# A change to a kernel

A Trainium2 kernel in Tile for eight cores. Each change is traced through the code before it is run; then its result is given, and at the end why.

## The inputs

From the reference program:

~~~python
D_MODEL = 1024
BATCH = 1
SEQ = 512
DEPTH = 2
N_MIXERS = 2
N_A = (DEPTH + 1) // 2
N_B = DEPTH // 2
HG_EXPAND = 128
HG_HEADS = D_MODEL // 128
HG_FDIM = HG_HEADS * HG_EXPAND
HG_VDIM = D_MODEL // HG_HEADS
HG_CHUNK = 64
FOX_HEAD_DIM = 64
FOX_HEADS = D_MODEL // FOX_HEAD_DIM
FOX_BLOCK = 128
D_FF = 4 * D_MODEL
N_MOD = 6
EPS = 1e-6
kernel_name = "hybrid_hgrn2_fox_adaln_block"
_drawn_inputs = setup_float32
def setup_float32(seed: int = 0) -> dict:
    key = jax.random.key(0)
    ks = jax.random.split(key, 20)
    D, F = D_MODEL, HG_FDIM
    nrm = jax.random.normal
    return {
        "x": nrm(ks[0], (BATCH, SEQ, D), jnp.float32),
        "c": nrm(ks[1], (BATCH, D), jnp.float32),
        "w_mod": nrm(ks[2], (DEPTH, D, N_MOD * D), jnp.float32) * (0.5 * D ** -0.5),
        "b_mod": nrm(ks[3], (DEPTH, N_MOD * D), jnp.float32) * 0.02,
        "norm1_w": 1.0 + 0.05 * nrm(ks[4], (DEPTH, D), jnp.float32),
        "norm2_w": 1.0 + 0.05 * nrm(ks[5], (DEPTH, D), jnp.float32),
        "hg_w_in": nrm(ks[6], (N_A, D, 2 * F + 2 * D), jnp.float32) * D ** -0.5,
        "hg_w_out": nrm(ks[7], (N_A, D, D), jnp.float32) * D ** -0.5,
        "hg_lb": 0.5 * nrm(ks[8], (DEPTH + 1, F), jnp.float32),
        "hg_gn_w": 1.0 + 0.05 * nrm(ks[9], (N_A, HG_VDIM), jnp.float32),
        "fox_w_in": nrm(ks[10], (N_B, D, 4 * D + FOX_HEADS), jnp.float32) * D ** -0.5,
        "fox_b_f": jax.random.uniform(ks[11], (N_B, FOX_HEADS), jnp.float32, 1.0, 4.0),
        "fox_qn_w": 1.0 + 0.05 * nrm(ks[12], (N_B, FOX_HEAD_DIM), jnp.float32),
        "fox_kn_w": 1.0 + 0.05 * nrm(ks[13], (N_B, FOX_HEAD_DIM), jnp.float32),
        "fox_w_out": nrm(ks[14], (N_B, D, D), jnp.float32) * D ** -0.5,
        "mlp_w1": nrm(ks[15], (DEPTH, D, D_FF), jnp.float32) * D ** -0.5,
        "mlp_w2": nrm(ks[16], (DEPTH, D_FF, D), jnp.float32) * D_FF ** -0.5,
        "final_w": 1.0 + 0.05 * nrm(ks[17], (D,), jnp.float32),
    }
def setup_float32(seed=0):
    import zlib
    import numpy as np
    out = dict(_drawn_inputs(seed))
    spreads = {}
    factors = {'norm1_w': 3.949,
     'hg_lb': 8.0,
     'hg_gn_w': 4.854,
     'fox_qn_w': 21.494,
     'fox_kn_w': 8.0,
     'norm2_w': 4.5}
    for name, (base, spread) in spreads.items():
        noise = np.random.default_rng([zlib.crc32(name.encode()), seed]).standard_normal(out[name].shape)
        drawn = base * np.exp(spread * noise) if base else spread * noise
        out[name] = __import__('jax').numpy.asarray(drawn.astype(out[name].dtype))
    for name, factor in factors.items():
        out[name] = (out[name] * factor).astype(out[name].dtype)
    return out
def setup_inputs():
    return {k: jnp.asarray(v).astype(jnp.bfloat16) for k, v in setup_float32(0).items()}
~~~

## The kernel

This version passes the check below. Parts that the changes do not touch are left out, as marked.

~~~python
import numpy as np
import concourse.bass as bass
from concourse import mybir
AF = mybir.ActivationFunctionType
ALU = mybir.AluOpType
AX = mybir.AxisListType
BF = mybir.dt.bfloat16
F32 = mybir.dt.float32
G = [list(range(8))]
R8 = ("core_a", "core_b", "hbm")
EPS = 1e-6
D, S = 1024, 512
NH = 2
N = S // NH
NB = N // 128
def input_shard_spec():
    return {
        "x": (None, None, R8),
        "c": (None, R8),
        "w_mod": (None, R8, None),
        "hg_w_out": (None, None, R8),
        "hg_lb": (None, R8),
        "fox_b_f": (None, R8),
        "fox_w_out": (None, None, R8),
        "mlp_w1": (None, None, R8),
        "mlp_w2": (None, R8, None),
    }
# ... lines 28 to 45 left out
def kernel(tc, ins, outs):
    nc = tc.nc
    from contextlib import ExitStack
    es = ExitStack()
    with es:
        cp = es.enter_context(tc.tile_pool(name="cp", bufs=1))
        wk = es.enter_context(tc.tile_pool(name="wk", bufs=2))
        pp = es.enter_context(tc.tile_pool(name="pp", bufs=1, space=bass.MemoryType.PSUM))
        ET = mybir.EngineType
        with tc.manual_schedule(engines={ET.PE, ET.Activation, ET.DVE, ET.Pool, ET.SP}):
            _body(tc, nc, ins, outs, cp, wk, pp)
def _body(tc, nc, ins, outs, cp, wk, pp):
    import ml_dtypes
    C = _consts()
    V, SC, PE, PL = nc.vector, nc.scalar, nc.tensor, nc.gpsimd
    ctr = [0]
    def nm(p):
        ctr[0] += 1
        return f"{p}_{ctr[0]}"
    def sb(shape, dt=F32, name="t"):
        return cp.tile(shape, dt, name=nm(name))
    def wt(shape, dt=F32, tag="t", bufs=2):
        return wk.tile(shape, dt, name=nm(tag), tag=tag, bufs=bufs)
    def ps(tag="mm", bufs=4, shape=(128, 512), dt=F32):
        return pp.tile(list(shape), dt, name=nm(tag), tag=tag, bufs=bufs)
    def psb():
        return ps("mm", 2)
    def psf():
        return ps("fl", 1)
    def psa():
        return ps("at", 2)
    def pss():
        return ps("sm", 1)
    def pso():
        return ps("o", 2)
    def warm(n, alloc=psf):
        p = alloc()
        for _ in range(n):
            PE.matmul(p[:], lhsT=onesb[:, 0:128], rhs=onesb[:], start=True, stop=True)
# ... lines 85 to 89 left out
    def ld(out, in_):
        nc.sync.dma_start(out=out, in_=in_)
    def gate(ap):
        V.memset(ap, 0.0)
# ... lines 94 to 107 left out
    def load_hw(i):
        sec = (1, 0, 3, 2)[i]
        ld(hw[:, :, i * 128:(i + 1) * 128], hwd[:, :, bass.ds(pid_sp * 128 + sec * 1024, 128)])
# ... lines 111 to 126 left out
    AT = sb([128, 4, 128], BF, "AT")
    PL.memset(AT[:], 0.0)
    hbrow, mbrow0, mbrow1, fbrow = (sb([128, n], BF, "brow") for n in (512, 512, 512, 514))
    PL.memset(hbrow[:], 0.0)
    splts = [sb([128, NB, 128], BF, "spl") for _ in range(NH)]
    th = sb([128, 1], F32, "cth")
    SC.activation(th[:], c_col[:], AF.Tanh, scale=0.5)
    ch = sb([128, 1], F32, "ch")
    V.tensor_scalar(ch[:], th[:], 0.5, 0.5, op0=ALU.mult, op1=ALU.add)
    cact = sb([128, 1], BF, "cact")
    V.tensor_mul(cact[:], ch[:], c_col[:])
# ... lines 138 to 149 left out
    def open_exchanges(which, tiles, views=()):
        if "cm" in coll:
            coll["cm"].__exit__(None, None, None)
        if which is None:
            return
        coll["dst"] = {k: t[:] for k, t in tiles.items()}
        n = len(tiles)
        if views:
            for k, f in views.items():
                coll["dst"][k] = f(tiles)
        coll["cm"] = tc.collective(replica_groups=G, shared_outs=[t[:] for t in tiles.values()], sems=len(coll["dst"]), stream="x")
        coll["cc"] = coll["cm"].__enter__()
        coll["sem"] = dict(zip(coll["dst"], coll["cc"].sems))
    def send(key, src, a2a=False):
        cc, dst, sem = coll["cc"], coll["dst"][key], coll["sem"][key]
        if a2a:
            inc = cc.remote_dma_broadcast_einops(dst, src, remote_sem=sem, rearrange="R p S f -> S p R f")
        else:
            inc = cc.remote_dma_broadcast_einops(dst, src, remote_sem=sem, repeat="R p f -> S p R f")
        cc.wait_inc(sem, inc, acquire=[dst])
        return dst
    def big(tag):
        return wt([128, 8, N], BF, tag, 4)
    def small():
        return wt([128, 8, NB], F32, "sse", 12)
# ... lines 175 to 184 left out
    xsse = send("xss", xss[:])
    mod = [sb([128, 48], F32, "mod") for _ in range(2)]
    pmod_tile = [None]
    def mod_mm(l, a, b, p=None):
        o_ = a
        if p is None:
            p = pss()
            pmod_tile[0] = p
        else:
            o_ = 0
        for m in range(a, b):
            PE.matmul(p[:, m - o_:m - o_ + 1], lhsT=wmod[l][:, m * 128:(m + 1) * 128], rhs=cact[:], start=True, stop=True)
        return p[:, 0:b - o_]
    def mod_out(p):
        mine = sb([128, p.shape[1]], F32, "mmine")
        V.tensor_copy(mine[:], p)
        return mine[:]
    def mod_recv(l, a, b, every):
        msum = sb([128, b - a], F32, "msum")
        V.tensor_reduce(msum[:], every.rearrange("p r f -> p f r"), axis=AX.X, op=ALU.add)
        V.tensor_add(mod[l][:, a:b], msum[:], bmod[l][:, a:b])
    mev = send("mod0a", mod_out(mod_mm(0, 0, 16)))
    for t in (mbrow0, mbrow1, fbrow):
        PL.memset(t[:], 0.0)
# ... lines 209 to 225 left out
    ld(ho[:], ins["hg_w_out"][0].rearrange("(k p) c -> p k c", p=128))
    w1 = [sb([128, 8, 512], BF, "w1")]
    w2 = [sb([128, 4, 1024], BF, "w2") for _ in range(2)]
    ld(w1[0][:], ins["mlp_w1"][0].rearrange("(k p) c -> p k c", p=128))
    ld(w2[0][:], ins["mlp_w2"][0].rearrange("(k p) c -> p k c", p=128))
    ld(wmod[1][:], ins["w_mod"][1])
# ... lines 232 to 238 left out
    PE.matmul(p[:, 0:128], lhsT=rows[:], rhs=identb, start=True, stop=True)
    cols = sb([128, 128], F32, "cols")
    V.tensor_copy(cols[:], p[:, 0:128])
    bmod = [cols[:, 0:48], cols[:, 48:96]]
    n1w = [cols[:, 96:104], cols[:, 104:112]]
    n2w = [cols[:, 112:120], cols[:, 120:128]]
    p = pss()
    PE.matmul(p[:, 0:3], lhsT=lrow[:], rhs=identb[0:3, 0:3], start=True, stop=True)
# ... lines 247 to 257 left out
    oml = sb([128, 1], F32, "oml")
    V.tensor_scalar(oml[:], lb[:], -1.0, 1.0, op0=ALU.mult, op1=ALU.add)
    fb = sb([128, 1], F32, "fb")
    V.tensor_scalar(fb[:], oml[:], 0.5, None, op0=ALU.mult)
# ... lines 262 to 266 left out
    V.tensor_scalar(kb[:], oml[:], -0.25, None, op0=ALU.mult)
    warm(7, pso)
    def own(dst, src, k):
        tmp = sb([128, k, 8], F32, "owntmp")
        V.tensor_mul(tmp[:], src.rearrange("p (m k) -> p m k", k=8), oneh[:].unsqueeze(1).to_broadcast([128, k, 8]))
        V.tensor_reduce(dst, tmp[:], axis=AX.X, op=ALU.add)
    def split_cols(rc, nb):
        hl = wt([128, 2, nb], BF, f"hl{nb}")
        V.tensor_copy(hl[:, 0, :], rc)
        V.tensor_sub(hl[:, 1, :], rc, hl[:, 0, :])
        return hl
    def bcast_cols(p2, hl, nb):
        for b in range(nb):
            for i in range(2):
                PE.matmul(p2[:, b * 128:(b + 1) * 128], lhsT=hl[:, i, b:b + 1].to_broadcast([128, 128]), rhs=identb, start=(i == 0), stop=(i == 1))
    def stats_0(sse, nb=NB):
        ss = wt([128, nb], F32, f"ss{nb}")
        V.tensor_reduce(ss[:], sse.rearrange("p r b -> p b r"), axis=AX.X, op=ALU.add)
        var = wt([128, nb], F32, f"var{nb}")
        V.tensor_scalar(var[:], ss[:], 1.0 / D, EPS, op0=ALU.mult, op1=ALU.add)
        r = wt([128, nb], F32, f"rs{nb}")
        PL.tensor_tensor(r[:], var[:], pwr[:, 0:nb], op=ALU.pow)
        return var, r, nb
    def stats_1(a):
        var, r, nb = a
        sd = wt([128, nb], BF, f"sd{nb}")
        V.tensor_mul(sd[:], var[:], r[:])
        return r, sd, split_cols(r[:], nb)
    def stats_a(sse, nb=NB):
        return stats_1(stats_0(sse, nb))
    def stats_act(sse, nb=NB, split=True):
        ss = wt([128, nb], F32, f"ss{nb}")
        V.tensor_reduce(ss[:], sse.rearrange("p r b -> p b r"), axis=AX.X, op=ALU.add)
        lv = wt([128, nb], F32, f"var{nb}")
        SC.activation(lv[:], ss[:], AF.Ln, bias=epscol[:], scale=1.0 / D)
        r = wt([128, nb], F32, f"rs{nb}")
        SC.activation(r[:], lv[:], AF.Exp, scale=-0.5)
        sd = wt([128, nb], BF, f"sd{nb}")
        SC.activation(sd[:], lv[:], AF.Exp, scale=0.5)
        return r, sd, split_cols(r[:], nb) if split else None
    def stats_b(a, nb=NB, alloc=pss, act=True, rb=True):
# ... lines 308 to 312 left out
        for b in range(nb):
            PE.matmul(p[:, b * 128:(b + 1) * 128], lhsT=sd[:, b:b + 1].to_broadcast([128, 128]), rhs=identb, start=True, stop=True)
        std_row = wt([128, nb * 128], BF, f"std_row{nb}", 1 if nb == 4 else 2)
        if act:
            V.tensor_copy(std_row[:], p[:, 0:nb * 128])
        r_bc = wt([128, nb * 128], F32, f"r_bc{nb}", 1 if nb == 4 else 2)
        if act and rb:
            SC.activation(r_bc[:], p2[:, 0:nb * 128], AF.Copy)
        return dict(r=r[:], std_row=std_row, r_bc=r_bc, p=p, p2=p2)
    st0 = stats_0(xsse, 4)
    mod_recv(0, 0, 16, mev)
    A1 = sb([128, 8], F32, "A1")
    V.tensor_scalar(A1[:], mod[0][:, 8:16], 1.0, None, op0=ALU.add)
    V.tensor_mul(A1[:], A1[:], n1w[0])
    shb = {}
    def make_sh(l, i):
        t = sb([128, 8], BF, "shb")
        V.tensor_copy(t[:], mod[l][:, 24 * i:24 * i + 8])
        shb[l, i] = t
    for k in range(8):
        if k % 4 == 3:
# ... lines 334 to 338 left out
    st0 = stats_1(st0)
    def bias_cols(sh, w, chunks, ncol, rows=True):
        p = pss()
        for m in chunks:
            mw = min(128, ncol - m * 128)
            for k in range(8):
                PE.matmul(p[0:mw, m:m + 1], lhsT=w[:, k, m * 128:m * 128 + mw], rhs=sh[:, k:k + 1], start=(k == 0), stop=(k == 7))
        if not rows:
            bf = sb([128, 4], F32, "bcolf")
            V.tensor_copy(bf[:], p[:, 0:4])
            return bf
        bc = sb([128, 5], BF, "bcol")
        lo, hi = chunks[0], min(chunks[-1] + 1, 4)
        V.tensor_copy(bc[:, lo:hi], p[:, lo:hi])
        if chunks[-1] == 4:
            V.tensor_copy(bc[0:ncol - 512, 4:5], p[0:ncol - 512, 4:5])
        return bc
    def bias_rows(bc, r, chunks, ncol, act=False):
        p = pss()
        for m in chunks:
            if m < 4:
                PE.matmul(p[:, m * 128:(m + 1) * 128], lhsT=bc[:, m:m + 1].to_broadcast([128, 128]), rhs=identb, start=True, stop=True)
        lo, hi = chunks[0] * 128, min(chunks[-1] + 1, 4) * 128
        if act:
# ... lines 363 to 365 left out
        if chunks[-1] == 4:
            mw = ncol - 512
            p = psf()
            PE.matmul(p[0:1, 0:mw], lhsT=bc[0:mw, 4:5], rhs=identb[0:mw, 0:mw], start=True, stop=True)
            V.tensor_copy(r[0:1, 512:ncol], p[0:1, 0:mw])
    def mm8(p, w, c0, cn, xa):
        for k in range(8):
            PE.matmul(p, lhsT=w[:, k, c0:c0 + cn], rhs=xa[:, k, :], start=(k == 0), stop=False)
    def r1(p, c0, cn, brow, std_row):
        PE.matmul(p, lhsT=brow[:, c0:c0 + cn], rhs=std_row[:], start=False, stop=True)
    def mm8_tok(p, w, c0, cn, xa, b):
        for k in range(8):
            PE.matmul(p, lhsT=xa[:, k, b * 128:(b + 1) * 128], rhs=w[:, k, c0:c0 + cn], start=(k == 0), stop=False)
    def r1_tok(p, c0, cn, brow, std_row, b):
        PE.matmul(p, lhsT=std_row[:, b * 128:(b + 1) * 128], rhs=brow[:, c0:c0 + cn], start=False, stop=True)
    xa = xT
    pf = psb()
    def pfk(*ks):
        for k in ks:
            PE.matmul(pf[:], lhsT=hw[:, k, 0:128], rhs=xa[:, k, :], start=(k == 0), stop=False)
    pfk(0, 1)
    bc0 = bias_cols(shb[0, 0], hw, [0, 1], 512)
    pfk(2, 3, 4, 5, 6, 7)
    st = stats_b(st0, 4)
    r_bc, std_row, r = st["r_bc"], st["std_row"], st["r"]
    bias_rows(bc0, hbrow, [0, 1], 512)
    pq = psb()
    def pqk(*ks):
        for k in ks:
            PE.matmul(pq[:], lhsT=hw[:, k, 128:256], rhs=xa[:, k, :], start=(k == 0), stop=False)
    pqk(0, 1, 2, 3)
    r1(pf[:], 0, 128, hbrow, std_row)
    zf = sb([128, S], F32, "zf4")
    for h in range(NH):
        sl = slice(h * N, (h + 1) * N)
        V.tensor_mul(zf[:, sl], pf[:, sl], r_bc[:, sl])
        SC.activation(zf[:, sl], zf[:, sl], AF.Tanh, scale=0.5)
    bc1 = bias_cols(shb[0, 0], hw, [2, 3], 512)
    pqk(4, 5, 6, 7)
    bias_rows(bc1, hbrow, [2, 3], 512)
    r1(pq[:], 128, 128, hbrow, std_row)
    T = sb([128, S], F32, "T4")
    V.tensor_scalar(T[:], zf[:], fb[:], fa[:], op0=ALU.mult, op1=ALU.add)
    KLs = [wt([128, S], BF, "KL4", 8)]
    SC.activation(KLs[0][:], zf[:], AF.Identity, bias=ka[:], scale=kb[:])
# ... lines 411 to 416 left out
    def tview(t, b_):
        return t[:].rearrange("p (n two b) -> p n two b", two=2, b=b_)
    def grow(src, lev, side, tag, bufs):
        b_ = 1 << (lev - 1)
        n2 = S // (2 * b_)
        t3 = tots[lev - 1][:].rearrange("p (n two) -> p n two", two=2)
        dst = wt([128, S], BF, tag, bufs)
        V.tensor_mul(tview(dst, b_)[:, :, side, :], tview(src, b_)[:, :, side, :], t3[:, :, 1 - side:2 - side].to_broadcast([128, n2, b_]))
        SC.activation(tview(dst, b_)[:, :, 1 - side, :], tview(src, b_)[:, :, 1 - side, :], AF.Copy)
        return dst
    def klev():
        lev = len(KLs)
        if lev < 8:
            KLs.append(grow(KLs[-1], lev, 0, "KL4", 8))
# ... lines 431 to 439 left out
    for i in range(2):
        pv = psa()
        for b in range(2 * i, 2 * i + 2):
            mm8_tok(pv[:, (b % 2) * 128:(b % 2 + 1) * 128], hw, 384, 128, xa, b)
            r1_tok(pv[:, (b % 2) * 128:(b % 2 + 1) * 128], 384, 128, hbrow, std_row, b)
        pvs.append(pv)
    QR = wt([128, S], BF, "QR4", 3)
    V.scalar_tensor_tensor(QR[:], tq[:], 1.0, zq[:], op0=ALU.add, op1=ALU.mult)
    q2 = wt([128, S], BF, "QR4", 3)
    V.tensor_mul(q2[:], QR[:], T[:])
    pa = [psb() for _ in range(2)]
    pmod = mod_mm(0, 16, 48)
    pcol = pmod_tile[0][:, 64:75]
    PE.matmul(pcol, lhsT=rows2[:], rhs=identb[0:11, 0:11], start=True, stop=True)
    def diag(lev, q, k):
        for g in range(16):
            blk, i = g // 4, g % 4
            o_ = (blk % 2) * 192 + lev * 32
            PE.matmul(pa[blk // 2][32 * i:32 * i + 32, o_:o_ + 32], lhsT=k[:, g * 32:(g + 1) * 32], rhs=q[:, g * 32:(g + 1) * 32], start=True, stop=True, tile_position=(0, 32 * i))
    diag(0, QR, KLs[0])
    QR = q2
    p67 = pso()
    pg = psf()
    def pgk(k):
        PE.matmul(pg[:], lhsT=hw[:, k, 256:384], rhs=xa[:, k, :], start=(k == 0), stop=False)
    for lev in range(1, 8):
        nQ = grow(QR, lev, 1, "QR4", 3)
        klev()
        KL = KLs[lev - 1]
        if lev <= 5:
            diag(lev, QR, KL)
            pgk(lev - 1)
        elif lev == 6:
            for g in range(8):
                o_ = (g // 2) * 32
                PE.matmul(p67[64 * (g % 2):64 * (g % 2) + 32, o_:o_ + 32], lhsT=KL[:, g * 64:g * 64 + 32], rhs=QR[:, g * 64 + 32:g * 64 + 64], start=True, stop=True, tile_position=(0, 64 * (g % 2)))
        else:
            for g in range(4):
                PE.matmul(p67[0:64, 128 + g * 64:192 + g * 64], lhsT=KL[:, g * 128:g * 128 + 64], rhs=QR[:, g * 128 + 64:g * 128 + 128], start=True, stop=True)
        QR = nQ
    KL = KLs[7]
    tot = tots[7]
    bl = lambda t, i: t[:, i * 128:(i + 1) * 128]
    q3 = sb([128, 128], BF, "q3")
    PL.tensor_scalar(q3[:], bl(QR, 3), tot[:, 2:3], None, op0=ALU.mult)
    k0 = sb([128, 128], BF, "k0")
    PL.tensor_scalar(k0[:], bl(KL, 0), tot[:, 1:2], None, op0=ALU.mult)
    px = pso()
    for i in range(2):
        PE.matmul(bl(px, i), lhsT=bl(KL, 2 * i), rhs=bl(QR, 2 * i + 1), start=True, stop=True)
    pgk(5)
    pgk(6)
    for i in range(2):
        SC.activation(AT[64 * i:64 * i + 32, :, 64 * i + 32:64 * i + 64], p67[64 * i:64 * i + 32, 0:128].rearrange("p (b t) -> p b t", b=4), AF.Copy)
    SC.activation(AT[0:64, :, 64:128], p67[0:64, 128:384].rearrange("p (b t) -> p b t", b=4), AF.Copy)
    x01 = sb([128, 2, 128], BF, "x01")
    def put_v(b):
        SC.activation(v[:, b, :], pvs[b // 2][:, (b % 2) * 128:(b % 2 + 1) * 128], AF.Copy, scale=r[:, b:b + 1])
    put_v(0)
    put_v(1)
    SC.activation(x01[:], px[:, 0:256].rearrange("p (i t) -> p i t", i=2), AF.Copy)
    put_v(2)
    put_v(3)
    am = sb([128, 4, 6, 32], F32, "am")
    a32 = sb([128, 4, 32], BF, "a32")
    zg = sb([128, S], BF, "zg4")
    tg = sb([128, S], BF, "tg4")
    gatet = sb([128, S], BF, "gate4")
    half = lambda t, h: t[:, h * N:(h + 1) * N]
    def fine_mask(i):
        V.tensor_mul(am[:, 2 * i:2 * i + 2, :, :], pa[i][:, 0:384].rearrange("p (b l t) -> p b l t", b=2, l=6), maskb.unsqueeze(1).to_broadcast([128, 2, 6, 32]))
    def fine_sum(i):
        with nc.allow_low_precision(reason="one level is nonzero per entry"):
            V.tensor_reduce(a32[:, 2 * i:2 * i + 2, :], am[:, 2 * i:2 * i + 2, :, :].rearrange("p b l t -> p b t l"), axis=AX.X, op=ALU.add)
    def fine_put(i):
        for j in range(4):
            sl = slice(32 * j, 32 * j + 32)
            V.tensor_copy(AT[sl, 2 * i:2 * i + 2, sl], a32[sl, 2 * i:2 * i + 2, :])
    def gate_z(h):
        V.tensor_mul(half(zg, h), half(pg, h), half(r_bc, h))
        SC.activation(half(tg, h), half(zg, h), AF.Tanh, scale=0.5)
    po = [None] * NH
    o = [None] * NH
    def out_blocks(h):
        po[h] = pso()
        for b in range(2):
            blk = 2 * h + b
            mm = [(v[:, blk, :], AT[:, blk, :])]
            if b == 1:
                mm.append((v[:, blk - 1, :], x01[:, h, :]))
            if h == 1:
                mm += [(v[:, i, :], xh[:, i, b * 128:(b + 1) * 128]) for i in range(2)]
            for i, (l_, r_) in enumerate(mm):
                PE.matmul(bl(po[h], b), lhsT=l_, rhs=r_, start=(i == 0), stop=(i == len(mm) - 1))
        sq = wt([128, N], BF, "sq")
        SC.activation(sq[:], po[h][:, 0:N], AF.Square)
        return sq
    def out_stat(sq):
        pm = pss()
        for b in range(NB):
            PE.matmul(pm[:, b:b + 1], lhsT=bl(sq, b), rhs=onesb[:, 0:1], start=True, stop=True)
        ms = wt([128, NB], F32, "oms")
        V.tensor_scalar(ms[:], pm[:, 0:NB], 1.0 / 128.0, EPS, op0=ALU.mult, op1=ALU.add)
        rso = wt([128, NB], F32, "rso")
        PL.tensor_tensor(rso[:], ms[:], pwr[:, 0:NB], op=ALU.pow)
        return rso
    def out_bc(rso):
        hl = split_cols(rso[:], NB)
        pb = psa()
        bcast_cols(pb, hl, NB)
        return pb
    def out_send(h, pb):
        gg = wt([128, N], F32, "gg")
        V.scalar_tensor_tensor(gg[:], pb[:, 0:N], gnh[:], half(gatet, h), op0=ALU.mult, op1=ALU.mult)
        o2 = wt([128, N], BF, "o2")
        V.tensor_mul(o2[:], po[h][:, 0:N], gg[:])
        o[h] = send(f"o{h}", o2[:])
    def gate_t(h):
        V.scalar_tensor_tensor(half(gatet, h), half(tg, h), 1.0, half(zg, h), op0=ALU.add, op1=ALU.mult)
    fine_mask(0)
    fine_sum(0)
    fine_put(0)
    fine_mask(1)
    ph = psa()
    for i, kk in enumerate((k0[:], bl(KL, 1))):
        for j, qq in enumerate((bl(QR, 2), q3[:])):
            PE.matmul(bl(ph, 2 * i + j), lhsT=kk, rhs=qq, start=True, stop=True)
    xh = sb([128, 2, 256], BF, "xh")
    SC.activation(xh[:], ph[:].rearrange("p (i t) -> p i t", i=2), AF.Copy)
    sq0 = out_blocks(0)
    pgk(7)
    r1(pg[:], 256, 128, hbrow, std_row)
    fine_sum(1)
    fine_put(1)
    mine0 = mod_out(pmod)
    cols2 = sb([128, 11], F32, "cols2")
    V.tensor_copy(cols2[:], pcol)
    mev = send("mod0b", mine0)
    rso0 = out_stat(sq0)
    gate_z(0)
    sq1 = out_blocks(1)
    pmod1 = psb()
    mod_mm(1, 0, 16, pmod1)
    gate_z(1)
    rso1 = out_stat(sq1)
    mod_mm(1, 16, 32, pmod1)
    gnh = sb([128, 1], F32, "gnh")
    V.tensor_scalar(gnh[:], cols2[:, 8:9], 0.5, None, op0=ALU.mult)
    pb0 = out_bc(rso0)
    gate_t(0)
    mod_mm(1, 32, 48, pmod1)
    pb1 = out_bc(rso1)
    out_send(0, pb0)
    gate_t(1)
    out_send(1, pb1)
    mod_recv(0, 16, 48, mev)
    make_sh(0, 1)
    qncol = sb([128, 1], F32, "qncol")
    V.tensor_scalar(qncol[:], cols2[:, 9:10], 0.125, None, op0=ALU.mult)
    kncol = cols2[:, 10:11]
    fw = wt([128, 8, 514], BF, "xf", 1)
    fwd = ins["fox_w_in"][0].rearrange("(k p) c -> p k c", p=128)
    causb = cst2[:, 0:128]
    bdb = cst2[:, 128:256]
    selb = cst2[:, 256:512].rearrange("p (h m) -> p h m", h=2)
    trif = sb([128, 128], F32, "trif")
    V.tensor_copy(trif[:], cst2[:, 512:640])
    onecol = sb([128, 1], F32, "onecol")
    V.memset(onecol[:], 1.0)
    def load_fw(i):
        sec = (0, 1, 3, 2)[i]
        gate(fw[0:1, 0, i * 128:i * 128 + 1])
        ld(fw[:, :, i * 128:(i + 1) * 128], fwd[:, :, bass.ds(pid_sp * 128 + sec * 1024, 128)])
    w1.append(wt([128, 8, 512], BF, "hw1", 1))
    mev1 = send("mod1", mod_out(pmod1[:, 0:48]))
    warm(7, psa)
    own_nw = sb([128, 4], F32, "own_nw")
    own(own_nw[:], cols[:, 96:128], 4)
    own_fw = sb([128, 1], F32, "own_fw")
    own(own_fw[:], cols2[:, 0:8], 1)
    dcat = sb([128, 2, 128], BF, "dcat")
    diagfw = dcat[:, 0, :]
    V.tensor_scalar(diagfw, identb, own_fw[:], None, op0=ALU.mult)
    PL.tensor_copy(dcat[:, 1, :], identb)
    gcat = sb([128, 2, 128], BF, "gcat")
    modo = [sb([128, 6], F32, "modo") for _ in range(2)]
    Aown = {}
    def make_A(l, i, w):
        t = sb([128, 1], F32, "Aown")
        V.tensor_scalar(t[:], modo[l][:, 3 * i + 1:3 * i + 2], 1.0, None, op0=ALU.add)
        V.tensor_mul(t[:], t[:], w)
        Aown[l, i] = t
    own(modo[0][:], mod[0][:], 6)
    make_A(0, 1, own_nw[:, 2:3])
    xres = {h: xown[:, h * N:(h + 1) * N] for h in range(NH)}
    xe, sse, gr2s, recvs, r2s = {}, {}, {}, {}, {}
    def sumsq(x, h, alloc=pss):
        nb = 1 if h in ("q0", "q1") else NB
        if alloc is not pss:
            yield
        sq = wt([128, nb * 128], BF, "sq" if nb == NB else "sqq")
        SC.activation(sq[:], x, AF.Square)
        yield
        p = alloc()
        for b in range(nb):
            PE.matmul(p[:, b:b + 1], lhsT=sq[:, b * 128:(b + 1) * 128], rhs=onesb[:, 0:1], start=True, stop=True)
        ssp = wt([128, nb], F32, f"ssp{nb}")
        V.tensor_copy(ssp[:], p[:, 0:nb])
        sse[h] = send(f"t{h}", ssp[:])
    def send_x(h, A, alloc=pss):
        x = xres[h]
        xa = wt([128, N], BF, "xa")
        V.tensor_scalar(xa[:], x, A, None, op0=ALU.mult)
        xe[h] = send(f"x{h}", xa[:])
        yield from sumsq(x, h, alloc)
    def send_final(h):
        x = xa = xres[h]
        n = 128 if h in ("q0", "q1") else N
        yield
        p = pso()
        for b in range(n // 128):
            PE.matmul(p[:, b * 128:(b + 1) * 128], lhsT=xa[:, b * 128:(b + 1) * 128], rhs=diagfw, start=True, stop=True)
        xt = wt([128, n], BF, "xt" if n == N else "xtq")
        V.tensor_copy(xt[:], p[:, 0:n])
        xe[h] = send(f"x{h}", xt[:])
        yield from sumsq(x, h)
    def outproj(h, w, g, A, alloc=pso, split=False):
        p = alloc()
        for k in range(8):
            if split and k == 4:
                yield
            PE.matmul(p[:, 0:N], lhsT=w[:, k, :], rhs=o[h][:, k, :], start=(k == 0), stop=(k == 7))
        yield
        xn = wt([128, N], F32, "xn", 2)
        V.scalar_tensor_tensor(xn[:], p[:, 0:N], g, xres[h], op0=ALU.mult, op1=ALU.add)
        xres[h] = xn[:]
        yield from send_x(h, A)
    def mlpsum(h, A, alloc=pss):
        p = pso()
        n = 128 if h in ("q0", "q1") else N
        for k in range(8):
            PE.matmul(p[:, 0:n], lhsT=identb, rhs=recvs[h][:, k, :], start=(k == 0), stop=(k == 7))
        if alloc is not pss:
            yield
        y = wt([128, n], F32, "tf")
        V.tensor_mul(y[:], p[:, 0:n], gr2s[h])
        if alloc is not pss:
            yield
        xn = wt([128, n], F32, "xn2", 2) if A is not None else wt([128, n], BF, "xa" if n == N else "xaq")
        V.tensor_add(xn[:], y[:], xres[h])
        xres[h] = xn[:]
        if alloc is not pss:
            yield
        yield from (send_final(h) if A is None else send_x(h, A, alloc))
    def x_tokens(h):
        xb = wt([128, N], BF, "varrow")
        PL.tensor_copy(xb[:], xres[h])
        yield
        p = pso()
        for b in range(NB):
            PE.matmul(p[:, b * 256:(b + 1) * 256], lhsT=xb[:, b * 128:(b + 1) * 128], rhs=dcat[:].rearrange("p a b -> p (a b)"), start=True, stop=True)
        xT = wt([128, 512], F32, "ms", 1)
        SC.activation(xT[:], p[:], AF.Copy)
        r2s["x"] = xT[:].rearrange("p (b a f) -> p b a f", b=NB, a=2)
    def tok_sum(q, h):
        xT, r2, k_ = r2s["x"], r2s[h][:, q:q + 1], f"q{q}"
        pA, pB = pso(), psa()
        for i, p in ((1, pB), (0, pA)):
            for k in range(8):
                PE.matmul(p[:, 0:128], lhsT=recvs[k_][:, k, :], rhs=gcat[:, i, :], start=(k == 0), stop=(k == 7))
        xs = wt([128, N], F32, "zf")[:, 0:128]
        V.scalar_tensor_tensor(xs, pB[:, 0:128], r2, xT[:, q, 1, :], op0=ALU.mult, op1=ALU.add)
        sq = wt([128, N], BF, "sq")[:, 0:128]
        ssp = wt([128, 1], F32, "ssp1")
        SC.activation(sq, xs, AF.Square, accum_out=ssp[:])
        sse[k_] = send(f"t{k_}", ssp[:])
        xt = wt([128, 128], BF, "xtq")
        V.scalar_tensor_tensor(xt[:], pA[:, 0:128], r2, xT[:, q, 0, :], op0=ALU.mult, op1=ALU.add)
        xe[k_] = send(f"x{k_}", xt[:])
    def mlp(h, l, brow, g, alloc, early, quarters=False, banks=None):
        xa = xe[h]
        a2 = wt([128, 4, N], BF, "a2")
        pl = [alloc() for _ in range(2)] if banks is None else {}
        st, zt = {}, {}
        def z(m):
            if m % 2 == 0:
                zt[0] = wt([128, 512], BF, "ar")
            t = zt[0][:, (m % 2) * N:(m % 2 + 1) * N]
            V.scalar_tensor_tensor(t, st["std_row"][:], brow[:, m:m + 1], pl[m][:, 0:N], op0=ALU.mult, op1=ALU.add)
            V.scalar_tensor_tensor(a2[:, m, :], t, 0.0, t, op0=ALU.max, op1=ALU.mult)
        def up(m, ks=range(8)):
            if banks is not None:
                if ks[0] == 0:
                    pl[m] = banks[m]()
                for k in ks:
                    PE.matmul(pl[m][:, 0:N], lhsT=w1[l][:, k, m * 128:(m + 1) * 128], rhs=xa[:, k, :], start=(k == 0), stop=(k == 7))
                return
            for k in ks:
                PE.matmul(pl[m // 2][:, (m % 2) * N:(m % 2 + 1) * N], lhsT=w1[l][:, k, m * 128:(m + 1) * 128], rhs=xa[:, k, :], start=(k == 0 and m % 2 == 0), stop=False)
        def act(i):
            for j in range(2):
                m = 2 * i + j
                PE.matmul(pl[i][:, j * N:(j + 1) * N], lhsT=brow[:, m * 128:(m + 1) * 128], rhs=st["std_row"][:], start=False, stop=(j == 1))
            ar = wt([128, 512], BF, "ar")
            SC.activation(ar[:], pl[i][:], AF.Relu)
            V.tensor_mul(a2[:, 2 * i:2 * i + 2, :], ar[:], ar[:])
        up(0, range(4))
        yield "u0"
        sta = stats_act(sse[h], split=quarters) if l else stats_a(sse[h])
# ... lines 749 to 789 left out
        def make_gr2():
            V.scalar_tensor_tensor(gr2[:], st["r_bc"][:], g, st["r_bc"][:], op0=ALU.mult, op1=ALU.mult)
        part = wt([128, 8, N], BF, "part", 1)
        if quarters:
            tq = [slice(q * 128, (q + 1) * 128) for q in range(2)]
            pq_ = [part[:].rearrange("p r f -> p (r f)").rearrange("p (q r f) -> p q r f", q=2, r=8)[:, q] for q in range(2)]
            def down(p, q, m0, n, kk):
                for kh in (kk[:2], kk[2:]):
                    for j in range(n):
                        for k in kh:
                            PE.matmul(p[:, j * 128:(j + 1) * 128], lhsT=w2[l][:, k, (m0 + j) * 128:(m0 + j + 1) * 128], rhs=a2[:, k, tq[q]], start=(k == 0 and j == 0), stop=(k == 3 and j == n - 1))
            def dst(q, m0, n):
                return pq_[q][:, m0:m0 + n, :].rearrange("p r f -> p (r f)")
            pA, pB, pB2, pC = alloc(), psf(), psb(), psb()
            down(pA, 0, 0, 4, (0, 1))
            down(pB, 0, 4, 2, (0, 1))
# ... lines 806 to 828 left out
        def down(p, i, kk):
            for j in range(2):
                m = 2 * i + j
                for k in kk:
                    PE.matmul(p[:, j * N:(j + 1) * N], lhsT=w2[l][:, k, m * 128:(m + 1) * 128], rhs=a2[:, k, :], start=(k == 0 and j == 0), stop=(k == 3 and j == 1))
# ... lines 834 to 867 left out
    class fox_proj:
        def __init__(s, h, brow):
            s.h, s.brow, s.xa, s.t0 = h, brow, xe[h], h * N
        def v(s, b):
            if b == 0:
                s.pv = psb()
            for k in range(8):
                PE.matmul(s.pv[:, b * 130:b * 130 + 130], lhsT=s.xa[:, k, b * 128:(b + 1) * 128], rhs=fw[:, k, 384:514], start=(b == 0 and k == 0), stop=False)
        def st0(s):
            s.st = stats_0(sse[s.h])
        def k(s, a=0, b=8):
            if a == 0:
                s.pk = [psf() if s.h else psb(), None]
            for k in range(a, b):
                PE.matmul(s.pk[0][:, 0:N], lhsT=fw[:, k, 128:256], rhs=s.xa[:, k, :], start=(k == 0), stop=False)
        def st1(s):
            s.st = stats_1(s.st)
        def st1a(s):
            var, r, nb = s.st
            s.sd = wt([128, nb], BF, f"sd{nb}")
            V.tensor_mul(s.sd[:], var[:], r[:])
        def st1b(s):
            var, r, nb = s.st
            s.hl = wt([128, 2, nb], BF, f"hl{nb}")
            V.tensor_copy(s.hl[:, 0, :], r[:])
        def st1c(s):
            var, r, nb = s.st
            V.tensor_sub(s.hl[:, 1, :], r[:], s.hl[:, 0, :])
            s.st = (r, s.sd, s.hl)
        def st2(s, part=None):
            if part in (None, 0):
                st = stats_b(s.st, alloc=pso if s.h else pss, act=part is None)
                s.r_bc, s.std_row, s.r, s.sp_, s.p2 = st["r_bc"], st["std_row"], st["r"], st["p"], st["p2"]
            if part == 1:
                V.tensor_copy(s.std_row[:], s.sp_[:, 0:N])
            if part == 2:
                SC.activation(s.r_bc[:], s.p2[:, 0:N], AF.Copy)
        def zp(s):
            for b in range(NB):
                PE.matmul(s.pv[:, b * 130:b * 130 + 130], lhsT=s.std_row[:, b * 128:(b + 1) * 128], rhs=s.brow[:, 384:514], start=False, stop=(b == NB - 1))
            s.zz = wt([128, NB, 2], F32, "zz")
        def z(s):
            s.zp()
            s.zv(0)
            s.zv(1)
            s.za()
        def var(s):
            s.varrow = wt([128, N], BF, "varrow")
            V.tensor_mul(s.varrow[:], s.std_row[:], s.std_row[:])
        def zv(s, b):
            if 1:
                V.scalar_tensor_tensor(s.zz[:, b, :], s.pv[:, b * 130 + 128:b * 130 + 130], s.r[:, b:b + 1], bfbc[:], op0=ALU.mult, op1=ALU.add)
        def za(s, i=None):
            if i != 1:
                s.az = wt([128, NB, 2], F32, "az")
                V.scalar_tensor_tensor(s.az[:], s.zz[:], -1.0, s.zz[:], op0=ALU.mult, op1=ALU.max)
            if i != 0:
                V.tensor_scalar(s.zz[:], s.zz[:], 0.0, None, op0=ALU.min)
        def q(s, a=0, b=8):
            if a == 0:
                s.pk[1] = psb() if s.h else psa()
            for k in range(a, b):
                PE.matmul(s.pk[1][:, 0:N], lhsT=fw[:, k, 0:128], rhs=s.xa[:, k, :], start=(k == 0), stop=False)
        def kb(s, i=0):
            PE.matmul(s.pk[i][:, 0:N], lhsT=s.brow[:, 128 - 128 * i:256 - 128 * i], rhs=s.std_row[:], start=False, stop=True)
        def sq(s, i):
            if i == 0:
                s.sqt = wt([128, 512], BF, "osq4", 1)
            SC.activation(s.sqt[:, i * N:(i + 1) * N], s.pk[i][:, 0:N], AF.Square)
        def ls(s, i):
            if i == 0:
                SC.activation(s.az[:], s.az[:], AF.Exp, scale=-1.0)
            else:
                SC.activation(s.az[:], s.az[:], AF.Ln, bias=1.0)
        def vf(s):
            for b in range(NB):
                SC.activation(vF[:, s.h * NB + b, :].rearrange("p (h c) -> p h c", h=2)[:, :, 0:64], s.pv[:, b * 130:b * 130 + 128].rearrange("p (h c) -> p h c", h=2), AF.Copy, scale=s.r[:, b:b + 1])
# ... lines 945 to 957 left out
        def F2(s):
            s.pF = pss()
            PE.matmul(s.pF[:, 0:4], lhsT=trif[:], rhs=s.src[:, 0:4], start=True, stop=False)
            PE.matmul(s.pF[:, 0:4], lhsT=onecol[:].to_broadcast([128, 128]), rhs=s.src[:, 4:8], start=False, stop=True)
        def g(s, a, b):
            if a == 0:
                s.pg = pso()
            for k in range(a, b):
                PE.matmul(s.pg[:, 0:N], lhsT=fw[:, k, 256:384], rhs=s.xa[:, k, :], start=(k == 0), stop=False)
            if b == 8:
                r1(s.pg[:, 0:N], 256, 128, s.brow, s.std_row)
        def pm(s, i):
            sl = slice(i * N, (i + 1) * N)
            PE.matmul(s.pk[i][:, N:2 * N], lhsT=bdb, rhs=s.sqt[:, sl], start=True, stop=False)
            PE.matmul(s.pk[i][:, N:2 * N], lhsT=epsmat[:], rhs=s.varrow[:], start=False, stop=True)
        def ms(s, i, j=None):
            if i == 0 and j != 1:
                s.mst = wt([128, 512], F32, "ms", 1)
            sl = slice(i * N, (i + 1) * N)
            if j != 1:
                SC.activation(s.mst[:, sl], s.pk[i][:, N:2 * N], AF.Ln)
            if j != 0:
                SC.activation(s.mst[:, sl], s.mst[:, sl], AF.Exp, scale=-0.5)
        def Fc(s):
            s.fc = wt([128, NB, 2], F32, "Fc")
            V.tensor_copy(s.fc[:], s.pF[:, 0:2 * NB].rearrange("p (b h) -> p b h", h=2))
            s.splt = splts[s.h]
            V.tensor_copy(s.splt[:, :, 0:2], s.pF[:, 0:2 * NB].rearrange("p (b h) -> p b h", h=2))
        def sp(s):
            hi, mid, lo = (s.splt[:, :, 2 * i:2 * i + 2] for i in range(3))
            res = wt([128, NB, 2], F32, "fsrc2")
            PL.tensor_sub(res[:], s.fc[:], hi)
            PL.tensor_sub(mid, s.fc[:], hi)
            PL.tensor_sub(lo, res[:], mid)
        def kn(s, i):
            sl = slice(64 * i, 64 * i + 64)
            V.scalar_tensor_tensor(kT[i][sl, s.t0:s.t0 + N], s.pk[0][sl, 0:N], kncol[sl, :], s.mst[sl, 0:N], op0=ALU.mult, op1=ALU.mult)
        def qn(s):
            qns[s.h] = wt([128, N], BF, "qn")
            V.scalar_tensor_tensor(qns[s.h][:], s.pk[1][:, 0:N], qncol[:], s.mst[:, N:2 * N], op0=ALU.mult, op1=ALU.mult)
        def nf(s):
            pF = pss()
            for b in range(NB):
                PE.matmul(pF[:, b * 128:(b + 1) * 128], lhsT=s.splt[:, b, :], rhs=identb, start=True, stop=True)
            SC.activation(nf[:, s.t0:s.t0 + N], pF[:, 0:N], AF.Copy)
        def sg0(s):
            s.zg = wt([128, N], F32, "zf")
            V.tensor_mul(s.zg[:], s.pg[:, 0:N], s.r_bc[:])
        def sge(s):
            SC.activation(s.zg[:], s.zg[:], AF.Exp, scale=-1.0)
        def sg1(s, e=PL):
            if e is PL:
                s.sge()
            e.tensor_scalar(s.zg[:], s.zg[:], 1e15, 1.0, op0=ALU.min, op1=ALU.add)
        def sg2(s, i):
            if i == 0:
                SC.activation(s.zg[:], s.zg[:], AF.Ln)
            else:
                s.gate = wt([128, N], BF, "gate")
                SC.activation(s.gate[:], s.zg[:], AF.Exp, scale=-1.0)
    class fox_attn:
        def __init__(s, h):
            s.h, s.qn, s.first = h, qns[h], True
            s.tiles = [[(b, 0), (b, 1)] for b in range(NB)] if h == 0 else [[(b, hd)] for b in range(NB) for hd in range(2)]
            s.S, s.X = {}, {}
            s.po = None
        def dims(s, i):
            b = s.tiles[i][0][0]
            qb = s.h * NB + b
            return len(s.tiles[i]), b, qb, (qb + 1) * 128
        def score(s, i, alloc):
            n, b, qb, L = s.dims(i)
            p = alloc()
            for j, (_, hd) in enumerate(s.tiles[i]):
                pj = p[:, j * L:(j + 1) * L]
                PE.matmul(pj, lhsT=s.qn[:, b * 128:(b + 1) * 128], rhs=kT[hd][:, 0:L], start=True, stop=False)
                PE.matmul(pj, lhsT=selb[:, hd, :], rhs=nf[:, 0:L], start=False, stop=False)
                PE.matmul(p[:, j * L + L - 128:(j + 1) * L], lhsT=identb, rhs=causb, start=False, stop=True)
            s.S[i] = p
        def mx(s, i):
            n, b, qb, L = s.dims(i)
            p = s.S[i]
            nmx = wt([128, 2], F32, "nmx", 4)
            V.tensor_reduce(nmx[:, 0:n], p[:, 0:n * L].rearrange("p (j l) -> p j l", j=n), axis=AX.X, op=ALU.max, negate=True)
            s.S[i] = (p, nmx)
        def ex(s, i):
            n, b, qb, L = s.dims(i)
            p, nmx = s.S[i]
            pr = wt([128, S], BF, "pr", 3)
            ls = wt([128, 2], F32, "ls", 4)
            for j in range(n):
                SC.activation(pr[:, j * L:(j + 1) * L], p[:, j * L:(j + 1) * L], AF.Exp, bias=nmx[:, j:j + 1], accum_out=ls[:, j:j + 1])
            s.S[i] = (pr, ls)
        def rcp(s, i):
            n, b, qb, L = s.dims(i)
            pr, ls = s.S[i]
            rl = wt([128, 2], F32, "rl", 4)
            V.reciprocal(rl[:, 0:n], ls[:, 0:n])
            s.S[i] = (pr, rl)
        def norm(s, i, rcp=True):
            if rcp:
                s.rcp(i)
            n, b, qb, L = s.dims(i)
            pr, rl = s.S[i]
            dgs = []
            for j in range(n):
                dg = wt([128, 128], BF, "dg", 4)
                V.tensor_scalar(dg[:], identb, rl[:, j:j + 1], None, op0=ALU.mult)
                dgs.append(dg)
            s.S[i] = (pr, dgs)
        def probs(s, i):
            n, b, qb, L = s.dims(i)
            pr, dgs = s.S[i]
            pt = psa()
            for j in range(n):
                for kb_ in range(qb + 1):
                    c0 = j * L + kb_ * 128
                    PE.matmul(pt[:, c0:c0 + 128], lhsT=pr[:, c0:c0 + 128], rhs=dgs[j][:], start=True, stop=True)
            s.S[i] = pt
        def pt(s, i, e=None):
            n, b, qb, L = s.dims(i)
            pT = wt([128, S], BF, "pT", 3)
            if e is V:
                V.tensor_copy(pT[:, 0:n * L], s.S[i][:, 0:n * L])
            else:
                SC.activation(pT[:, 0:n * L], s.S[i][:, 0:n * L], AF.Copy)
            s.X[i] = pT
        def outp(s, i):
            n, b, qb, L = s.dims(i)
            if s.po is None:
                s.po = pso()
            for j, (_, hd) in enumerate(s.tiles[i]):
                for kb_ in range(qb + 1):
                    c0 = j * L + kb_ * 128
                    PE.matmul(s.po[:, b * 128:(b + 1) * 128], lhsT=vF[:, kb_, 128 * hd:128 * hd + 128], rhs=s.X[i][:, c0:c0 + 128],
                              start=s.first, stop=(i == len(s.tiles) - 1 and j == n - 1 and kb_ == qb))
                    s.first = False
        def og(s):
            og = wt([128, N], BF, "o2")
            V.tensor_mul(og[:], s.po[:, 0:N], s.gate[:])
            o[s.h] = send(f"o{s.h}", og[:])
    def final(h):
        nb = 1 if h in ("q0", "q1") else NB
        ss = wt([128, nb], F32, f"ss2{nb}")
        V.tensor_reduce(ss[:], sse[h].rearrange("p r b -> p b r"), axis=AX.X, op=ALU.add)
        r = wt([128, nb], F32, f"fr{nb}")
        SC.activation(r[:], ss[:], AF.Ln, bias=epscol[:], scale=1.0 / D)
        SC.activation(r[:], r[:], AF.Exp, scale=-0.5)
        yield
        ev = xe[h].rearrange("p r (b f) -> p b r f", b=nb)
        for b in range(nb):
            if b:
                yield
            ot = ots[:, 2 + int(h[1]) if nb == 1 else b]
            if h == "q1":
                V.tensor_scalar(ot[:, 0:7, :], ev[:, b, 0:7, :], r[:, b:b + 1], None, op0=ALU.mult)
                SC.activation(ot[:, 7:8, :], ev[:, b, 7:8, :], AF.Copy, scale=r[:, b:b + 1])
            else:
                V.tensor_scalar(ot[:], ev[:, b, :, :], r[:, b:b + 1], None, op0=ALU.mult)
            t0 = (N + 128 * int(h[1]) if nb == 1 else h * N) + b * 128
            nc.sync.dma_start(out=outs[0][0, t0:t0 + 128, :], in_=ot.rearrange("p r f -> p (r f)"))
    def step(g, n=1):
        for _ in range(n):
            if next(g, 0) == 0:
                return False
        return True
    def run(g):
        while step(g):
            pass
    op = [outproj(h, ho, modo[0][:, 2:3], Aown[0, 1][:]) for h in range(NH)]
    mbrow = [mbrow0, mbrow1]
    A4 = [0, 1, 2, 3]
    A5 = [0, 1, 2, 3, 4]
    step(op[0], 2)
    step(op[1], 2)
    bc = bias_cols(shb[0, 1], w1[0], [0, 1, 2, 3], 512)
    run(op[0])
    run(op[1])
    warm(2)
    bias_rows(bc, mbrow[0], A4, 512)
    load_fw(0)
    gate(fw[0:1, 0, 512:513])
    ld(fw[:, :, 512:514], fwd[:, :, bass.ds(pid_sp * 2 + 4096, 2)])
    load_fw(1)
    load_fw(2)
    load_fw(3)
    gate(w1[1][0:1, 0, 0:1])
    ld(w1[1][:], ins["mlp_w1"][1].rearrange("(k p) c -> p k c", p=128))
    open_exchanges("B", {"a0": big("exB"), "x0": big("exB"), "a1": big("exB"), "x1": big("exB"), "t0": small(), "t1": small()})
    warm(5)
    m0 = mlp(0, 0, mbrow[0], modo[0][:, 5:6], psb, False)
    step(m0, 2)
    step(m0, 4)
    m1 = mlp(1, 0, mbrow[0], modo[0][:, 5:6], psa, True)
    step(m1, 2)
    step(m0, 3)
    mod_recv(1, 0, 48, mev1)
    own(modo[1][:], mod[1][:], 6)
    make_A(1, 0, own_nw[:, 1:2])
    make_A(1, 1, own_nw[:, 3:4])
    make_sh(1, 0)
    make_sh(1, 1)
    run(m0)
    gate(w2[1][0:1, 0, 0:1])
    ld(w2[1][:], ins["mlp_w2"][1].rearrange("(k p) c -> p k c", p=128))
    step(m1, 2)
    bc = bias_cols(shb[1, 0], fw, A5, 514)
    step(m1)
    bias_rows(bc, fbrow, A5, 514)
    step(m1)
    bcol1 = bias_cols(shb[1, 1], w1[1], A4, 512, False)
    s0 = mlpsum(0, Aown[1, 0][:])
    step(s0)
    step(m1, 2)
    run(s0)
    run(m1)
    SC.preload_act_table_set("natural_log_exp_and_others")
    s1 = mlpsum(1, Aown[1, 0][:], psa)
    f0 = fox_proj(0, fbrow)
    f0.v(0)
    f0.st0()
    f0.v(1)
    f0.k()
    f0.st1()
    f0.st2()
    f0.var()
    f0.g(0, 3)
    step(s1)
    f0.kb(0)
    f0.sq(0)
    f0.zp()
    f0.q(0, 4)
    f0.pm(0)
    f0.q(4, 8)
    f0.kb(1)
    step(s1)
    f0.zv(0)
    f0.zv(1)
    step(s1)
    f0.za(0)
    step(s1)
    f0.za(1)
    f0.ms(0, 0)
    f0.ls(0)
    f0.ls(1)
    f0.sq(1)
    f0.ms(0, 1)
    step(s1)
    f0.F1()
    f0.F2()
    f0.pm(1)
    f0.ms(1)
    f0.vf()
    f0.kn(0)
    f0.Fc()
    f0.sp()
    run(s1)
    f0.kn(1)
    f0.g(3, 8)
    f0.qn()
    f0.sg0()
    f1 = fox_proj(1, fbrow)
    f0.nf()
    f1.v(0)
    f0.sge()
    f1.k(0, 3)
    f1.st0()
    a0 = fox_attn(0)
    a0.score(0, psa)
    a0.mx(0)
    f1.st1a()
    f0.sg1(V)
    f1.st1b()
    f1.st1c()
    a0.ex(0)
    a0.score(1, psa)
    f0.sg2(0)
    open_exchanges("C", {"o0": big("exA"), "o1": big("exA"), "x0": big("exA"), "x1": big("exA"), "t0": small(), "t1": small()})
    a0.mx(1)
    a0.ex(1)
    f1.k(3, 8)
    f1.st2(0)
    a0.norm(0)
    a0.probs(0)
    a0.pt(0)
    f1.st2(1)
    f1.kb(0)
    f1.sq(0)
    a0.norm(1)
    f1.var()
    f1.v(1)
    f1.zp()
    f1.zv(0)
    f1.zv(1)
    f1.za()
    f0.sg2(1)
    a0.gate = f0.gate
    a0.probs(1)
    a0.pt(1)
    f1.pm(0)
    f1.ms(0, 0)
    f1.ls(0)
    f1.ms(0, 1)
    f1.ls(1)
    f1.st2(2)
# ... lines 1263 to 1276 left out
    for i in range(2):
        PL.tensor_scalar(gcat[:, i, :], dcat[:, i, :], modo[1][:, 5:6], None, op0=ALU.mult)
    f1.kn(1)
    f1.g(0, 8)
# ... lines 1281 to 1283 left out
    f1.vf()
    op = [outproj(h, fo, modo[1][:, 2:3], Aown[1, 1][:], pso) for h in range(NH)]
    a1 = fox_attn(1)
    step(op[0])
    a1.score(0, psa)
    step(op[0])
    a1.mx(0)
    a1.ex(0)
    a1.score(1, psa)
    a1.mx(1)
    a1.ex(1)
    run(op[0])
    a1.score(2, psf)
    a1.score(3, psb)
    a1.norm(0)
    a1.probs(0)
# ... lines 1300 to 1305 left out
    a1.ex(3)
    m0 = mlp(0, 1, bcol1, modo[1][:, 5:6], psb, False, False, (psb, psb, psf, psa))
    step(m0)
    a1.probs(1)
# ... lines 1310 to 1327 left out
    def quarter(key, q):
        return lambda tiles: tiles[key][:].rearrange("p r f -> p (r f)").rearrange("p (q r f) -> p q r f", q=2, r=8)[:, q]
# ... lines 1330 to 1335 left out
    run(m0)
    m1 = mlp(1, 1, bcol1, modo[1][:, 5:6], psa, "mid", True, (psa, psa, psb, psb))
    xtok = x_tokens(1)
    step(xtok)
# ... lines 1340 to 1366 left out
~~~

## The check

Each version is built for the chip and then run in the instruction-level simulator with its race detector on. The run must end, and the outputs must be finite and agree with the reference within bounds. A version can fail by a data race, a semaphore race, a deadlock, NaN or inf, wrong values, a read of memory that it has not written, or a refusal by the build. The simulator fills memory that was never written with NaN and refuses most reads of bytes that still belong to an earlier tile. Tile gives a tile its slot at its first write; tiles of one tag take their slots in the order in which the code first writes them, while other ready work may be reordered; a deadlock over slots is found when the kernel is built.

## Change 1, to the kernel above

~~~diff
--- before.py
+++ after.py
@@ -560,39 +560,51 @@
     fine_sum(0)
     fine_put(0)
     fine_mask(1)
+    sq0 = out_blocks(0)
     ph = psa()
     for i, kk in enumerate((k0[:], bl(KL, 1))):
         for j, qq in enumerate((bl(QR, 2), q3[:])):
             PE.matmul(bl(ph, 2 * i + j), lhsT=kk, rhs=qq, start=True, stop=True)
     xh = sb([128, 2, 256], BF, "xh")
     SC.activation(xh[:], ph[:].rearrange("p (i t) -> p i t", i=2), AF.Copy)
-    sq0 = out_blocks(0)
+    fine_sum(1)
+    fine_put(1)
+    rso0 = out_stat(sq0)
     pgk(7)
     r1(pg[:], 256, 128, hbrow, std_row)
-    fine_sum(1)
-    fine_put(1)
     mine0 = mod_out(pmod)
     cols2 = sb([128, 11], F32, "cols2")
     V.tensor_copy(cols2[:], pcol)
     mev = send("mod0b", mine0)
-    rso0 = out_stat(sq0)
+    sq1 = out_blocks(1)
     gate_z(0)
-    sq1 = out_blocks(1)
+    gate_z(1)
     pmod1 = psb()
     mod_mm(1, 0, 16, pmod1)
-    gate_z(1)
+    warm(3, psb)
+    pb0 = out_bc(rso0)
+    gate_t(0)
     rso1 = out_stat(sq1)
-    mod_mm(1, 16, 32, pmod1)
     gnh = sb([128, 1], F32, "gnh")
     V.tensor_scalar(gnh[:], cols2[:, 8:9], 0.5, None, op0=ALU.mult)
-    pb0 = out_bc(rso0)
-    gate_t(0)
-    mod_mm(1, 32, 48, pmod1)
-    pb1 = out_bc(rso1)
+    mod_mm(1, 16, 32, pmod1)
     out_send(0, pb0)
     gate_t(1)
+    pb1 = out_bc(rso1)
+    mod_mm(1, 32, 48, pmod1)
+    own_nw = sb([128, 4], F32, "own_nw")
+    own(own_nw[:], cols[:, 96:128], 4)
     out_send(1, pb1)
     mod_recv(0, 16, 48, mev)
+    modo = [sb([128, 6], F32, "modo") for _ in range(2)]
+    Aown = {}
+    def make_A(l, i, w):
+        t = sb([128, 1], F32, "Aown")
+        V.tensor_scalar(t[:], modo[l][:, 3 * i + 1:3 * i + 2], 1.0, None, op0=ALU.add)
+        V.tensor_mul(t[:], t[:], w)
+        Aown[l, i] = t
+    own(modo[0][:], mod[0][:], 6)
+    make_A(0, 1, own_nw[:, 2:3])
     make_sh(0, 1)
     qncol = sb([128, 1], F32, "qncol")
     V.tensor_scalar(qncol[:], cols2[:, 9:10], 0.125, None, op0=ALU.mult)
@@ -612,9 +624,7 @@
         ld(fw[:, :, i * 128:(i + 1) * 128], fwd[:, :, bass.ds(pid_sp * 128 + sec * 1024, 128)])
     w1.append(wt([128, 8, 512], BF, "hw1", 1))
     mev1 = send("mod1", mod_out(pmod1[:, 0:48]))
-    warm(7, psa)
-    own_nw = sb([128, 4], F32, "own_nw")
-    own(own_nw[:], cols[:, 96:128], 4)
+    warm(3, psa)
     own_fw = sb([128, 1], F32, "own_fw")
     own(own_fw[:], cols2[:, 0:8], 1)
     dcat = sb([128, 2, 128], BF, "dcat")
@@ -622,15 +632,6 @@
     V.tensor_scalar(diagfw, identb, own_fw[:], None, op0=ALU.mult)
     PL.tensor_copy(dcat[:, 1, :], identb)
     gcat = sb([128, 2, 128], BF, "gcat")
-    modo = [sb([128, 6], F32, "modo") for _ in range(2)]
-    Aown = {}
-    def make_A(l, i, w):
-        t = sb([128, 1], F32, "Aown")
-        V.tensor_scalar(t[:], modo[l][:, 3 * i + 1:3 * i + 2], 1.0, None, op0=ALU.add)
-        V.tensor_mul(t[:], t[:], w)
-        Aown[l, i] = t
-    own(modo[0][:], mod[0][:], 6)
-    make_A(0, 1, own_nw[:, 2:3])
     xres = {h: xown[:, h * N:(h + 1) * N] for h in range(NH)}
     xe, sse, gr2s, recvs, r2s = {}, {}, {}, {}, {}
     def sumsq(x, h, alloc=pss):
@@ -1129,8 +1130,8 @@
     A4 = [0, 1, 2, 3]
     A5 = [0, 1, 2, 3, 4]
     step(op[0], 2)
+    bc = bias_cols(shb[0, 1], w1[0], [0, 1, 2, 3], 512)
     step(op[1], 2)
-    bc = bias_cols(shb[0, 1], w1[0], [0, 1, 2, 3], 512)
     run(op[0])
     run(op[1])
     warm(2)
@@ -1144,7 +1145,6 @@
     gate(w1[1][0:1, 0, 0:1])
     ld(w1[1][:], ins["mlp_w1"][1].rearrange("(k p) c -> p k c", p=128))
     open_exchanges("B", {"a0": big("exB"), "x0": big("exB"), "a1": big("exB"), "x1": big("exB"), "t0": small(), "t1": small()})
-    warm(5)
     m0 = mlp(0, 0, mbrow[0], modo[0][:, 5:6], psb, False)
     step(m0, 2)
     step(m0, 4)
~~~

### Trace

1. Hunks in order.
   - Hunk 1a: `out_blocks(0)` moves ahead of `ph`; `fine_sum(1)`, `fine_put(1)` and `out_stat(sq0)` move ahead of `pgk(7)`. Tags `o`, `at`, `fl`, `sm`.
   - Hunk 1b: `mod_out(pmod)`, the `cols2` copy and `send("mod0b")` now follow `out_stat(sq0)`. Tag `sm`, one buffer.
   - Hunk 1c: `out_blocks(1)` and both `gate_z` calls precede `pmod1`; `warm(3, psb)` is added; `out_bc`, `out_stat(sq1)`, `out_send` and the `mod_mm(1, ...)` slices are interleaved anew. Tags `o`, `fl`, `mm`, `at`, `sm`.
   - Hunk 1d: `own_nw`, `modo`, `Aown`, `make_A` and their uses move up.
   - Hunk 2: `warm(7, psa)` becomes `warm(3, psa)`; `own_nw` leaves.
   - Hunk 3: the old `modo`/`make_A` block goes.
   - Hunk 4: `bias_cols(shb[0, 1], ...)` moves between the two `step(op[.], 2)` calls.
   - Hunk 5: `warm(5)` goes.

2. `out_blocks(0)` before `ph`: is every operand written? It reads `v`, `AT[:, 0, :]`, `AT[:, 1, :]` and `x01`. `put_v(0..3)`, `x01`, `fine_put(0)` and the ACT copies into `AT` all stand earlier; `xh` is read only when `h == 1`. Its bank is the `o` slot of `p67`, last read by the ACT copies into `AT`. Closed.

3. `ph = psa()` takes the slot of `pvs[0]`, drained by `put_v(0)` and `put_v(1)`, both earlier on ACT. `out_blocks(1)` reads `xh` and AT blocks 2 and 3, written by the `xh` activation and `fine_put(1)`, both still earlier. Its `po[1]` takes the slot of `px`, drained by the `x01` copy. Closed.

4. Tag `sm`: who holds its only bank when `out_stat(sq0)` runs? `def pss(): return ps("sm", 1)` gives one slot. The earlier `pmod = mod_mm(0, 16, 48)` calls `pss()`, writes columns 16..47, and `pcol = pmod_tile[0][:, 64:75]` is written by another matmul into the same tile. The readers are `mine0 = mod_out(pmod)`, which does `V.tensor_copy(mine[:], p)`, and `V.tensor_copy(cols2[:], pcol)`. No printed line between the tile's first write and hunk 1 reads it. So at `out_stat(sq0)` the bank is live with two reads pending.

5. What does `out_stat(sq0)` need now? `pm = pss()` must receive that bank at the first of its two matmuls (`NB` = 2). They wait for the `mine` and `cols2` copies. Next in code comes `V.tensor_scalar(ms[:], pm[:, 0:NB], ...)`, which waits for those matmuls. On VectorE the new order is `fine_sum(1)`, `fine_put(1)`, `ms`, then `mine`, then `cols2`.
   - Before the change the order was `mine`, `cols2`, `ms`, so the slot was free in time.
   - Now `ms` waits on PE, PE waits on the release of `pmod`, and the release waits on two VectorE copies behind `ms`.

6. Can VectorE run `mine` ahead of `ms`? The body runs inside `tc.manual_schedule(engines={ET.PE, ET.Activation, ET.DVE, ET.Pool, ET.SP})`, which names all five engines, so the written order is taken as each engine's order. The PSUM page of the Trainium skill also states that the VectorE queue is strict FIFO, so the hardware will not step past the blocked `ms`. No other bank is available: the tags take 2 + 1 + 2 + 1 + 2 = 8 banks, all PSUM has. The cycle is closed.

7. Remaining places, tag `mm`: `pmod1` takes the slot of `pa[0]`, and `warm(3, psb)` that of `pa[1]`; `fine_mask(0)` and `fine_mask(1)` read those earlier. `pmod1` stays live until `mod_out(pmod1[:, 0:48])`, with no third `psb()` in between in the printed code. Sound.

8. Tag `at`: `pb0` takes the slot of `pvs[1]`, `pb1` that of `ph`; the tile of `warm(3, psa)` follows `pb0`, read by `out_send(0, pb0)` earlier. `out_stat(sq1)` would take `sm` after `ms` has read `pm`. No second cycle.

9. Moved names: `own`, `oneh` and `cols` predate the new place; `mod[0]` columns 16..47 are written by `mod_recv(0, 16, 48, mev)` just before `own(modo[0][:], mod[0][:], 6)`. `own_nw` precedes `make_A`. Hunk 4: `bias_cols` drains its own `sm` tile before `run(op[0])` asks for one, and the two `o` slots hold one tile per `op`. `bias_rows` is partly left out and unaffected in place.

10. Weighing: one fault, certain on every schedule that keeps the written engine order. The single `sm` bank is requested by `pm` before the VectorE reads that free `pmod`, and the requester's own reader stands in front of them. The forecast is a deadlock over slots, found when the kernel is built.

Verdict before the run: it deadlocks (chance of passing: 4 in 100).

### Result

The version deadlocked.

~~~text
concourse.bass_interp.DeadlockException: Deadlock detected!
Tile sm_138_698 (needed by I-699, InstMatmult from kernel.py::540) is waiting for a slot of tag 'sm' of pool 'pp' (bufs=1); all of that tag's slots are held by sm_111_468.
If the tiles on a line above must be live at the same time, raise bufs= for their tag or give some of them another tag.
Core 0, ins I-700, InstMatmult from kernel.py::540 deadlocked waiting for instruction I-699, InstMatmult from kernel.py::540 to start in instruction I-700
Core 0, ins I-702, InstTensorScalarPtr from kernel.py::542 deadlocked waiting for instruction I-700, InstMatmult from kernel.py::540 to complete in instruction I-702
Core 0, ins I-702, InstTensorScalarPtr from kernel.py::542 deadlocked waiting for instruction I-699, InstMatmult from kernel.py::540 to complete in instruction I-702
Core 0, ins I-704, InstTensorTensor from kernel.py::544 deadlocked waiting for instruction I-702, InstTensorScalarPtr from kernel.py::542 to complete in instruction I-704
Core 0, ins I-705, InstMatmult from kernel.py::464 deadlocked waiting for instruction I-700, InstMatmult from kernel.py::540 to start in instruction I-705
Core 0, ins I-706, InstMatmult from kernel.py::375 deadlocked waiting for instruction I-705, InstMatmult from kernel.py::464 to start in instruction I-706
Core 0, ins I-708, InstTensorCopy from kernel.py::200 deadlocked waiting for instruction I-702, InstTensorScalarPtr from kernel.py::542 to start in instruction I-708
Core 0, ins I-710, InstTensorCopy from kernel.py::577 deadlocked waiting for instruction I-708, InstTensorCopy from kernel.py::200 to start in instruction I-710
Core 0, ins I-711, InstRemoteDMABroadcastHostgenTriggerAnt from kernel.py::168 deadlocked waiting for instruction I-708, InstTensorCopy from kernel.py::200 to complete in instruction I-711
Core 0, ins I-711, InstRemoteDMABroadcastHostgenTriggerAnt from kernels/tile_own_08643d93
~~~

## Trying a fix

Step 5 found this fault. `sm_138_698` is `pm`, `sm_111_468` the tile of `pmod`. I-699 is the first matmul of `out_stat(sq0)`, I-702 the `ms` read; I-708 (`mine`) and I-710 (`cols2`) stand behind it. The patch puts both copies ahead of `ms`. The message is cut at I-711.

~~~diff
--- before.py
+++ after.py
@@ -570,11 +570,11 @@
     fine_sum(1)
     fine_put(1)
-    rso0 = out_stat(sq0)
-    pgk(7)
-    r1(pg[:], 256, 128, hbrow, std_row)
     mine0 = mod_out(pmod)
     cols2 = sb([128, 11], F32, "cols2")
     V.tensor_copy(cols2[:], pcol)
     mev = send("mod0b", mine0)
+    rso0 = out_stat(sq0)
+    pgk(7)
+    r1(pg[:], 256, 128, hbrow, std_row)
     sq1 = out_blocks(1)
     gate_z(0)
~~~

Both copies now need only matmuls issued long before and stand ahead of `ms`, so the `sm` bank frees before `pm` needs it. `out_stat(sq0)` stays ahead of `pgk(7)` as the change wanted. No tile or bank is added. The remaining risk is a second fault in the new orders of tags `mm`, `at` and `o`, or in the moved `bias_cols`, which the deadlock would have hidden; the recount finds their earlier readers ahead of each request. Chance of passing: 91 in 100.

The patched version passed the check.

The run confirms that the slot cycle is gone and that the orders left in `mm`, `at` and `o` pass the check; the patched version was not run on a chip. The patch cures the fault and keeps `out_stat(sq0)` ahead of `pgk(7)`. It gives up the wish to have `ms` before the two copies on VectorE. Moving `send("mod0b", mine0)` up too was not needed, since it reads no PSUM.

## Why change 1 failed

A tile of a one-buffer tag gets its slot at its first write, only once the reads and writes of the earlier holder are done, and under the `tc.manual_schedule` here, which names all five engines, each engine keeps the written order. That the slot is given at the first write is the rule of the check, and the message shows that write waiting while the earlier tile holds the slot; the written order comes from `tc.manual_schedule` and is borne out by the message for TensorE and VectorE.

Before the change, `mine0` and the `cols2` copy stood above `out_stat(sq0)`, so both reads of the old holder preceded `ms` on VectorE.

On a chip. The build stops while the instructions are being ordered, so no program exists and nothing reaches a chip.

The trace in hindsight. The forecast of a deadlock was right. Step 5 decided it, on the holder identified in step 4.

Step 4 is false in "writes columns 16..47". With `p` None, `o_ = a` is 16, and `p[:, m - o_:m - o_ + 1]` for `m` from 16 to 47 gives columns 0..31, as `return p[:, 0:b - o_]` confirms. `pcol` at 64:75 is disjoint either way, so the cycle stands.

Step 6 inferred from the name `manual_schedule` that the written order binds each engine; the message's waits of one VectorE instruction for an earlier one to start bear that out for VectorE. The patched version keeps the rest of the change, so the closings in steps 2, 3 and 7 to 9 met no failure, though no run tested them one by one.

To carry over. When a block that takes a tile from a tag whose slots are all still held is moved up under a manual schedule, list the reads and writes still pending on the tile whose slot it will take, and check that none of them stands behind, or waits through other instructions for, an instruction that needs the new tile.
